# A change to a kernel

A Trainium2 kernel in raw Bass. Each change is traced through the code before it is run; then its result is given, and at the end why.

## The inputs

From the reference program:

~~~python
D_MODEL = 1024
BATCH = 1
SEQ = 256
DEPTH = 2
PLE_DIM = 256
GRID_W = 64
NA_HEADS = 8
NA_HEAD_DIM = 64
NA_ROWS = 8
NA_COLS = 16
NA_BAND = 2 * NA_COLS
NA_NCB = GRID_W // NA_COLS
NA_WIDTH = NA_HEADS * NA_HEAD_DIM
MLA_HEADS = 8
MLA_NOPE = 64
MLA_ROPE = 32
MLA_V = 64
MLA_Q_LORA = 768
MLA_KV_LORA = 256
MLA_WIDTH = MLA_HEADS * MLA_V
ROPE_THETA = 10000.0
Q_BLOCK = 128
N_IN = 3 * NA_WIDTH + MLA_Q_LORA + MLA_KV_LORA + MLA_ROPE + 2 * D_MODEL
D_FF = 2816
N_EXPERTS = 8
TOP_K = 2
D_FF_EXPERT = 3584
N_DENSE = (DEPTH + 1) // 2
N_MOE = DEPTH // 2
DEEPNORM_ALPHA = (2 * DEPTH) ** 0.25
DEEPNORM_BETA = (8 * DEPTH) ** -0.25
LN_EPS = 1e-5
RMS_EPS = 1e-6
MASK_VALUE = -1e30
DEPTH_2 = 1
HEAD_DIM = 64
N_HEADS_A = 4
N_HEADS_C = 4
N_HEADS_D = 4
CONV_CH = 4 * HEAD_DIM
CONV_K = 3
MIX_WIDTH = (N_HEADS_A + N_HEADS_C + N_HEADS_D) * HEAD_DIM + CONV_CH
N_GROUPS = MIX_WIDTH // HEAD_DIM
BLOCK = 128
CMP_LEN = 32
CMP_STRIDE = 16
CMP_HIDDEN = 256
SEL_BLOCK = 64
N_SELECT = 16
def setup_inputs(seed=0):
    out = dict(first_inputs(seed))
    for name, value in second_inputs(seed + 1).items():
        if name != "x":
            out[name + "_2"] = value
    return out
def setup_inputs(seed=0):
    import zlib
    import numpy as np
    out = dict(_drawn_inputs(seed))
    spreads = {}
    factors = {'b_gate': 8.0,
     'q_norm_g': 8.0,
     'w_uq': 2.714,
     'kv_norm_g': 8.0,
     'na_rpb': 8.0,
     'moe_b_router': 3.648,
     'b_gate_2': 8.0,
     'g_q_nsa_2': 8.0,
     'g_k_cmp_2': 8.0,
     'g_k_slc_2': 8.0,
     'g_k_win_2': 8.0,
     'pe_k_cmp_2': 7.783,
     'g_q_dil_2': 8.0,
     'g_k_dil_2': 8.0,
     'g_out_2': 3.729,
     'g_ffn_2': 4.663}
    for name, (base, spread) in spreads.items():
        noise = np.random.default_rng([zlib.crc32(name.encode()), seed]).standard_normal(out[name].shape)
        drawn = base * np.exp(spread * noise) if base else spread * noise
        out[name] = jnp.asarray(drawn.astype(out[name].dtype))
    for name, factor in factors.items():
        out[name] = (out[name] * factor).astype(out[name].dtype)
    return out
~~~

## The kernel

This version passes the check below. Parts that the changes do not touch are left out, as marked.

~~~python
from contextlib import ExitStack
import numpy as np
import concourse.bass as bass
from concourse import mybir
from concourse.alu_op_type import AluOpType as ALU
F32 = mybir.dt.float32
I32 = mybir.dt.int32
U32 = mybir.dt.uint32
ACT = mybir.ActivationFunctionType
AX_X = mybir.AxisListType.X
P = 128
SEQ = 256
QT = SEQ // P
D = 1024
DT = D // P
# ... lines 16 to 22 left out
MLA_H, NOPE, ROPE = 8, 64, 32
# ... lines 24 to 33 left out
EXPERTS, FFE = 8, 3584
FET = FFE // P
# ... lines 36 to 44 left out
               ("gta", 12), ("cvb", 256), ("cvc", 256), ("cvu", 256), ("qc", 256), ("kc", 256), ("vc", 256),
               ("qd", 256), ("kd", 256), ("vd", 256)):
    COL2[_n] = (_at, _w)
    _at += _w
# ... lines 49 to 56 stand in the diff
    for g in range(downs + 1):
        for _ in range(2):
            if p < pairs:
                out.append(("pair", p))
                p += 1
# ... lines 62 to 68 stand in the diff
CONST_W = {"ident": 128, "ones": 128, "flip": 128, "head_mean": 128, "before": 128, "from_here": 128,
           "cos": SEQ, "sin": SEQ, "turn": ROPE, "na_mask": GRID_W, "iota": 128, "iota8": 8,
           "one": 1, "ln_eps": 1, "rms_eps": 1}
CONST2_W = {"dist": QT * SEQ, "dist_dil": QT * SEQ, "times_dil": QT * SEQ, "past": QT * SEQ,
            "dist_cmp": QT * N_CMP, "vis_cmp": QT * N_CMP}
def offsets(widths):
    out, at = {}, 0
    for n, w in widths.items():
        out[n] = (at, at + w)
        at += w
    return out, at
# ... lines 80 to 86 left out
def shape_constants():
# ... lines 88 to 102 left out
    turn = np.zeros((ROPE, ROPE))
# ... lines 104 to 136 left out
def build(nc, t):
    with ExitStack() as ctx:
        def sb(name, shape, dt=F32):
            return ctx.enter_context(nc.sbuf_tensor(name, shape, dt))
        def sem(name):
            return ctx.enter_context(nc.semaphore(name))
# ... lines 143 to 147 left out
        arena_mla = sb("arena_mla", [P, 4096])
        arena_o = sb("arena_o", [P, 2048])
# ... lines 150 to 159 left out
        def cut(arena, widths):
            out, at = [], 0
            for w in widths:
                out.append(arena[:, at:at + w])
                at += w
            assert at <= arena.shape[1]
            return out
        def tiles(ap, n):
            return ap.rearrange("p (t s) -> p t s", t=n)
        def const(name):
            return consts[:, slice(*CONST_AT[name])]
        def param(name):
            return params[:, slice(*PARAM_AT[name])]
        q_na, k_na, v_na, v_mla = [tiles(a, n) for a, n in zip(cut(arena_gate, [1024] * 4), (4, 4, QT, QT))]
        gates = tiles(arena_gate[:, :], 2 * DT)
        ple_gate = gates[:, 0:DT, :]
        q_mla, k_mla = [tiles(a, MLA_H) for a in cut(arena_mla, [2048, 2048])]
        o_na, o_mla = [tiles(a, 4) for a in cut(arena_o, [1024, 1024])]
        na_bias = arena_bias[:, :].rearrange("p (h j c) -> p h j c", h=NA_H, j=BIAS_ROWS)
        lat, merged = work, work
        k_rope = probs[NOPE:MLA_QK, 0, 0, :]
        ff_h, ff_silu = cut(arena_mla, [2048, 1024])
# ... lines 182 to 197 stand in the diff
        grp, qa, kk, kca, vca = cut(arena_gate, [2048, 1024, 512, 256, 256])
        grp, qa, kk = tiles(grp, DT), tiles(qa, A_H), tiles(kk, 2)
        qkd, qc, kc, vc, vd, cvb, cvc = cut(arena_mla, [1024, 512, 512, 512, 512, 512, 512])
        qkd = tiles(qkd, 4)
        qc, kc, vc, vd, cvb, cvc = [tiles(a, 2) for a in (qc, kc, vc, vd, cvb, cvc)]
        gu, vs, vw, win_k, win_v, hid_k, hid_v, gate_l, gate_s, k_cmp, v_cmp, conv = cut(
            arena_o, [2 * (SEQ + 2), 128, 128, 16 * N_CMP, 16 * N_CMP, 2 * N_CMP, 2 * N_CMP, 24, 24, N_CMP, HD, 512])
        gu, vs, vw, hid_k, hid_v, conv = [tiles(a, 2) for a in (gu, vs, vw, hid_k, hid_v, conv)]
        win_k, win_v = [tiles(a, 16) for a in (win_k, win_v)]
# ... lines 207 to 214 left out
        onehot = tmp[:, 0, 0:64].rearrange("p (n t e) -> p n t e", n=4, t=QT)
        act_ps = [ctx.enter_context(nc.psum_tensor(f"act_ps{i}", [P, 512], F32)) for i in range(2)]
        dve_ps = [ctx.enter_context(nc.psum_tensor(f"dve_ps{i}", [P, 512], F32)) for i in range(2)]
# ... lines 218 to 220 left out
        def acc(j):
            return acc_ps[j // 2][:, (j % 2) * SEQ:(j % 2 + 1) * SEQ]
        x_loaded, consts_loaded = sem("x_loaded"), sem("consts_loaded")
        bias_loaded, bias_masked = sem("bias_loaded"), sem("bias_masked")
        const2_loaded = sem("const2_loaded")
        weights_here = [sem(f"weights_here{i}") for i in range(SLOTS)]
        act_tile_ready, act_tile_done = sem("act_tile_ready"), sem("act_tile_done")
        dve_tile_ready, dve_tile_done = sem("dve_tile_ready"), sem("dve_tile_done")
        down_used = sem("down_used")
        act_step, dve_step = sem("act_step"), sem("dve_step")
        squares_ready, x_ready, z_ready, normed = sem("squares_ready"), sem("x_ready"), sem("z_ready"), sem("normed")
        scores_ready, max_ready, exp_done = sem("scores_ready"), sem("max_ready"), sem("exp_done")
        probs_ready, probsT_ready, probsT_copied = sem("probs_ready"), sem("probsT_ready"), sem("probsT_copied")
        pv_ready, out_copied = sem("pv_ready"), sem("out_copied")
        routed, exp_gap, sel_ready, overflow_ready = sem("routed"), sem("exp_gap"), sem("sel_ready"), sem("overflow_ready")
# ... lines 236 to 242 stand in the diff
        gate_ready = sem("gate_ready")
        stick_scores, stick_masked, stick_log, stick_soft = (
            sem("stick_scores"), sem("stick_masked"), sem("stick_log"), sem("stick_soft"))
        stick_sums, stick_left, stick_attn, stick_pv, stick_out = (
            sem("stick_sums"), sem("stick_left"), sem("stick_attn"), sem("stick_pv"), sem("stick_out"))
        out_ready, out_stored = sem("out_ready"), sem("out_stored")
        def panel(w, c0, c1):
            return w[:, c0:c1].rearrange("(k p) n -> p k n", p=P)
        def halves(src):
            k, n = src.shape[1], src.shape[2]
            def dmas(slot):
                dst = slot[:, 0:k * n].rearrange("p (k n) -> p k n", k=k)
                h = k // 2
                return [(dst[:, 0:h, :], src[:, 0:h, :]), (dst[:, h:k, :], src[:, h:k, :])]
            return dmas
        def pair_block(w1, w3, p):
            def dmas(slot):
                return [(tiles(slot[:, i * 2048:(i + 1) * 2048], DT), panel(w, p * 256, (p + 1) * 256))
                        for i, w in enumerate((w1, w3))]
            return dmas
        def down_block(w2, g, f_tiles):
            f1 = min(4 * g + 4, f_tiles)
            return halves(w2[4 * g * P:f1 * P, :].rearrange("(f p) n -> p f n", p=P))
        def ple_block(l):
            def dmas(slot):
# ... lines 268 to 297 left out
        for names, what in (("qa vsa", "AAAADDAD"), ("kwa gta", "ADD"), ("cvb cvc", "AAAA"), ("cvu qc", "DDAA"),
                            ("kc vc", "AAD"), ("qd kd", "AAAA"), ("vd vd", "D")):
            first, last = names.split()
            plan += [(halves(panel(w, COL2[first][0], sum(COL2[last]))), what)]
        plan += [(halves(panel(t["w1_k_cmp"], 0, CMP_HID)), "A"), (halves(panel(t["w1_v_cmp"], 0, CMP_HID)), "A"),
                 (None, "DD" + "A" * 6 + "A" * 4)]
        plan += [(halves(panel(t["w_out_2"], 512 * i, 512 * (i + 1))), "DDDD") for i in range(2)]
        plan += [(None, "A")] + ffn_plan(t["w_gate_2"], t["w_up_2"], t["w_down_2"], FFT2)
        blocks, n = [], Counts()
        for dmas, what in plan:
            n.a, n.d, n.w = n.a + what.count("A"), n.d + what.count("D"), n.w + what.count("W")
            if dmas:
                blocks.append((dmas, {"A": (act_tile_ready, n.a), "D": (dve_tile_ready, n.d),
                                      "W": (down_used, n.w)}[what[-1]]))
        total = n
# ... lines 313 to 320 stand in the diff
        def add_job(**job):
            jobs.append(dict(dict(keys=SEQ, bias=None, slope=0.0, times=None, vis=None, gate=None, add=False), **job))
        for l in range(LAYERS):
            for h in range(NA_H):
                add_job(kind="na", q=q_na[rows(h), h // 2, :], k=k_na[rows(h), h // 2, :],
                        v=[v_na[:, i, h * HD:(h + 1) * HD] for i in range(QT)], out=o_na[rows(h), h // 2, :],
                        at=rows(h), bias=na_bias[:, h])
            for h in range(MLA_H):
                add_job(kind="mla", q=q_mla[0:MLA_QK, h, :], k=k_mla[0:MLA_QK, h, :],
                        v=[v_mla[:, i, h * HD:(h + 1) * HD] for i in range(QT)], out=o_mla[rows(h), h // 2, :],
                        at=rows(h))
        for h in range(A_H):
            into = dict(q=qa[0:HD, h, :], out=grp[rows(h), h // 2, :], at=rows(h), slope=SLOPES_A[h])
            add_job(kind="far", k=k_cmp[0:HD, :], v=[v_cmp[0:N_CMP, :]], keys=N_CMP, bias=const2["dist_cmp"],
                    vis=const2["vis_cmp"], gate=gate_s[:, :, h, 0], **into)
            add_job(kind="far", k=kk[0:HD, 0, :], v=[vs[:, i, :] for i in range(QT)], bias=const2["dist"],
                    gate=gate_s[:, :, h, 1], add=True, **into)
            add_job(kind="far", k=kk[0:HD, 1, :], v=[vw[:, i, :] for i in range(QT)], bias=const2["dist"],
                    gate=gate_s[:, :, h, 2], add=True, **into)
        for h in range(D_H):
            add_job(kind="far", q=qkd[rows(h), h // 2, :], k=qkd[rows(h), 2 + h // 2, :],
                    v=[vd[:, i, h * HD:(h + 1) * HD] for i in range(QT)], out=grp[rows(h), 6 + h // 2, :], at=rows(h),
# ... lines 343 to 347 left out
        def _(sp):
            def load(i):
                dmas, _ = blocks[i]
# ... lines 351 to 362 stand in the diff
                base = EXPERTS * turn
                for b in range(SLOTS):
                    if turn == 0:
                        sp.wait_ge(*blocks[before_moe - SLOTS + b][1])
                    else:
                        sp.wait_ge(*moe_used(MOE_BLOCKS - SLOTS + b, base - 1))
                    load_expert_block(0, b, base)
                def rest(e):
                    for b in range(SLOTS, MOE_BLOCKS):
                        sp.wait_ge(*moe_used(b - SLOTS, e + base))
                        load_expert_block(e, b, base)
                with sp.Fori(0, EXPERTS - 1) as e:
                    rest(e)
                    for b in range(SLOTS):
                        sp.wait_ge(*moe_used(MOE_BLOCKS - SLOTS + b, e + base))
                        load_expert_block(e + 1, b, base)
                rest(EXPERTS - 1)
            sp.dma_start(x[:, :, :], t["x"].rearrange("(k p) s -> p k s", p=P)).then_inc(x_loaded, 16)
            for i in range(before_moe):
                if i >= SLOTS:
                    sp.wait_ge(*blocks[i - SLOTS][1])
                load(i)
            load_experts(0)
# ... lines 386 to 393 stand in the diff
                else:
                    sp.wait_ge(*blocks[i - SLOTS][1])
                load(i)
            out_rows = t["out"].rearrange("(k p) s -> p k s", p=P)
            for b in range(4):
                sp.wait_ge(out_ready, b + 1)
                sp.dma_start(out_rows[:, 2 * b:2 * b + 2, :], x[:, 2 * b:2 * b + 2, :]).then_inc(out_stored, 16)
            sp.wait_ge(out_stored, 16 * 4)
        @block.gpsimd
        def _(pool):
            for l in range(LAYERS):
# ... lines 405 to 409 left out
                nc.gpsimd.tensor_tensor(flat, flat, mask, ALU.add).then_inc(bias_masked, 1)
        @block.tensor
        def _(pe):
# ... lines 413 to 430 left out
            def product(out, lhs, rhs, first=True, last=True):
                for k in range(len(lhs)):
                    m = nc.tensor.matmul(out, lhs[k], rhs[k], start=first and k == 0, stop=last and k == len(lhs) - 1)
                return m
            def cols(w, c0, c1):
                return [w[:, k, c0:c1] for k in range(w.shape[1])]
# ... lines 437 to 448 left out
            def norm_sum(matrix, src):
                product(act_bank()[:, 0:SEQ], [matrix] * len(src), src).then_inc(act_tile_ready, 1)
            def layer_norm(k):
                product(dve_bank()[:, 0:SEQ], [const("ones")] * DT, k_tiles(z)).then_inc(dve_tile_ready, 1)
                pe.wait_ge(squares_ready, k)
                norm_sum(const("ones"), k_tiles(work))
            def attention(first, count):
# ... lines 456 to 469 left out
                def turn(a):
# ... lines 471 to 480 left out
                def values(a):
# ... lines 482 to 487 left out
                    product(out, j["v"], [probsT[0:ks, a % 2, i, :] for i in range(len(j["v"]))]).then_inc(pv_ready, 1)
# ... lines 489 to 496 left out
            def swiglu(f_tiles, rhs):
                for kind, i in ffn_order(f_tiles):
# ... lines 499 to 507 left out
                    else:
                        f = min(4, f_tiles - 4 * i)
                        w = weights(f, D)
                        pe.wait_ge(dve_tile_done, h_first + 4 * i + f)
                        for j in range(DT):
                            for k in range(f):
                                m = nc.tensor.matmul(acc(j), w[:, k, j * P:(j + 1) * P], ff_h[:, i % 2, k, :],
                                                     start=(i == 0 and k == 0 and j % 2 == 0),
                                                     stop=(4 * i + k == f_tiles - 1), skip_group_check=True)
                        m.then_inc(down_used, 1)
# ... lines 518 to 568 stand in the diff
                if l:
                    pe.wait_ge(x_ready, 2 * l)
                xs = k_tiles(x)
                feature_tiles("A", weights(DT, 512), xs)
                feature_tiles("D", weights(DT, 512), xs)
                w = weights(DT, 512)
                for i in range(QT):
                    product(act_bank()[:, :], token_tiles(x, i), [w[:, k, :] for k in range(DT)])\
                        .then_inc(act_tile_ready, 1)
                for _ in range(2):
                    feature_tiles("D", weights(DT, 512), xs)
                w = weights(DT, ROPE)
                product(dve_bank()[NOPE:MLA_QK, 0:SEQ], cols(w, 0, ROPE), xs).then_inc(dve_tile_ready, 1)
                pe.wait_ge(normed, 2 * l + 1)
                norm_sum(const("ones"), k_tiles(z, QLT))
# ... lines 584 to 589 left out
                for h in range(MLA_H):
                    product(dve_bank()[0:NOPE, 0:SEQ], cols(w, h * P, h * P + NOPE), kv).then_inc(dve_tile_ready, 1)
# ... lines 592 to 599 left out
                    nc.tensor.matmul(dve_bank()[turned, :], const("turn")[turned, :], q_mla[turned, 2 * i:2 * i + 2, :],
                                     start=True, stop=True).then_inc(dve_tile_ready, 1)
                nc.tensor.matmul(dve_bank()[turned, 0:SEQ], const("turn")[turned, :], k_rope, start=True, stop=True)\
# ... lines 603 to 607 left out
                feature_tiles("D", weights(4, D), k_tiles(o_na, 4))
                feature_tiles("D", weights(4, D), k_tiles(o_mla, 4))
                pe.wait_ge(dve_tile_done, n.d)
                for _ in range(2):
                    feature_tiles("D", weights(DT, 512), k_tiles(merged))
# ... lines 613 to 620 left out
                feature_tiles("D", w, k_tiles(p_l, 2))
                if l == 0:
                    swiglu(FT, xs)
                else:
                    bank = dve_bank()
                    for i in range(QT):
                        m = product(bank[:, 8 * i:8 * i + 8], token_tiles(x, i),
                                    [param("router_w")[:, 8 * k:8 * k + 8] for k in range(DT)])
                    m.then_inc(dve_tile_ready, 1)
                    for i in range(QT):
                        for half in range(2):
                            bank = act_bank()
                            for k in range(4):
                                m = nc.tensor.transpose(bank[:, k * P:(k + 1) * P],
                                                        x[:, 4 * half + k, i * P:(i + 1) * P], const("ident"))
                            m.then_inc(act_tile_ready, 1)
                    for b in range(4):
# ... lines 638 to 653 stand in the diff
            norm_sum(const("ones"), k_tiles(work))
            pe.wait_ge(normed, 4 + 1)
            zs = k_tiles(z)
            def token_major(w, c0, width):
                bank = dve_bank()
                for i in range(QT):
                    m = product(bank[:, i * width:(i + 1) * width], token_tiles(z, i),
# ... lines 661 to 663 left out
            for h in range(A_H):
                product(act_bank()[0:HD, 0:SEQ], cols(w, h * HD, (h + 1) * HD), zs).then_inc(act_tile_ready, 1)
            for name in ("kca", "vca"):
                bank, c0 = dve_bank(), COL2[name][0]
# ... lines 668 to 671 left out
            product(act_bank()[0:HD, 0:SEQ], cols(w, c0, c0 + HD), zs).then_inc(act_tile_ready, 1)
            token_major(w, COL2["vsa"][0], HD)
            w = weights(DT, 140)
            product(act_bank()[0:HD, 0:SEQ], cols(w, 0, HD), zs).then_inc(act_tile_ready, 1)
# ... lines 676 to 679 left out
            feature_tiles("D", w[:, :, 0:256], zs)
# ... lines 681 to 686 left out
            for i, win in enumerate((win_k, win_v)):
                w = weights(16, CMP_HID)
                pe.wait_ge(windows_ready, i + 1)
                bank = act_bank()
# ... lines 691 to 696 left out
            product(dve_bank()[0:HD, 0:N_CMP], k_tiles(w2_k, 2), k_tiles(hid_k, 2)).then_inc(dve_tile_ready, 1)
            product(dve_bank()[0:N_CMP, 0:HD], k_tiles(hid_v, 2), k_tiles(w2_v, 2)).then_inc(dve_tile_ready, 1)
# ... lines 699 to 719 left out
            for h in range(C_H):
# ... lines 721 to 723 left out
                bank = score_ps[h % 2]
# ... lines 725 to 740 left out
                feature_tiles("D", weights(DT, 512), k_tiles(work))
            pe.wait_ge(squares_ready, 7)
            norm_sum(const("ones"), k_tiles(work))
# ... lines 744 to 747 left out
        def _(act):
# ... lines 749 to 754 left out
            def read(out, func, rows=slice(0, P), width=SEQ, **kw):
                bank = ready()
                nc.scalar.activation(out, bank[rows, 0:width], func, **kw).then_inc(act_tile_done, 1)
            def load_bias(l):
                r = t["na_rpb"][l]
                for h in range(NA_H):
                    for half in range(2):
# ... lines 762 to 764 left out
                        act.dma_start(na_bias[half * GRID_W:(half + 1) * GRID_W, h], src).then_inc(bias_loaded, 16)
# ... lines 766 to 773 left out
            def attention(first, count, at_exp=None):
# ... lines 775 to 786 left out
                def copy(a):
# ... lines 788 to 792 left out
                    nc.scalar.activation(probsT[0:ks, a % 2, 0:kt, :].rearrange("p t s -> p (t s)"),
                                         turn_ps[0:ks, 0:kt * SEQ], ACT.Copy).then_inc(probsT_copied, 1)
# ... lines 795 to 799 left out
                    if s >= 1:
                        copy(first + s - 1)
            def swiglu(f_tiles):
# ... lines 803 to 824 stand in the diff
            def load_const2():
                act.dma_start(arena_bias[:, 0:CONST2_N], t["consts2"]).then_inc(const2_loaded, 16)
                act.dma_start(arena_bias[:, CONST2_N:CONST2_N + 4 * HD], t["w2_cmp"]).then_inc(const2_loaded, 16)
            act.wait_ge(consts_loaded, 32)
            d_tiles = 0
            for l in range(LAYERS):
                for j in range(4):
                    read(q_na[:, j, :], ACT.Copy, scale=HD ** -0.5)
                for i in range(QT):
                    read(v_na[:, i, :], ACT.Copy, width=512)
# ... lines 835 to 853 left out
                else:
                    for i in range(QT):
                        for half in range(2):
                            read(x_tok[:, i, half * 512:(half + 1) * 512], ACT.Copy, width=512)
                    act.wait_ge(routed, 1)
                    nc.scalar.activation(route[:, 2:4], route[:, 0:2], ACT.Exp).then_inc(exp_gap, 1)
                    experts(0)
# ... lines 861 to 867 stand in the diff
            square(work[:, :, :], x[:, :, :], squares_ready)
            root(std[:, 0, :], 1.0 / D, "rms_eps")
            for h in range(A_H):
                read(qa[0:HD, h, :], ACT.Copy, rows=slice(0, HD))
            read(kk[0:HD, 0, :], ACT.Copy, rows=slice(0, HD))
            read(kk[0:HD, 1, :], ACT.Copy, rows=slice(0, HD))
            for out in (cvb, cvc):
                for j in range(2):
                    read(out[:, j, :], ACT.Copy)
            for j in range(2):
                read(qc[:, j, :], ACT.Copy, scale=HD ** -0.5)
            for j in range(2):
                read(kc[:, j, :], ACT.Copy)
# ... lines 881 to 905 left out
            nc.scalar.activation(work[:, :, :], work[:, :, :], ACT.Ln, bias=const("one")).then_inc(stick_log, 1)
# ... lines 907 to 920 left out
        def _(dve):
# ... lines 922 to 928 left out
            def step(ins):
                n.step += 1
                ins.then_inc(dve_step, 1)
                dve.wait_ge(dve_step, n.step)
# ... lines 933 to 936 left out
            def layer_norm(l, which):
                bank = ready()
# ... lines 939 to 953 left out
            def attention(first, count):
                def maxima(a):
# ... lines 956 to 958 left out
                    bank = score_ps[b]
# ... lines 960 to 970 left out
                    V.tensor_scalar(neg_max[:, b, :], rinv[:, b, :], -1.0, None, ALU.mult).then_inc(max_ready, 1)
# ... lines 972 to 992 left out
                def output(a):
# ... lines 994 to 996 left out
                    if j["add"]:
                        dve.wait_ge(out_copied, a)
                        V.tensor_tensor(j["out"], j["out"], src, ALU.add).then_inc(out_copied, 1)
# ... lines 1000 to 1013 left out
            def swiglu(f_tiles):
                for f in range(f_tiles):
                    bank = ready()
                    act_tiles(1)
                    V.tensor_tensor(ff_h[:, f // 4 % 2, f % 4, :], bank[:, 0:SEQ], ff_silu[:, f % 4, :], ALU.mult)\
                        .then_inc(dve_tile_done, 1)
            def router():
                bank = ready()
# ... lines 1022 to 1027 stand in the diff
                for i in range(QT):
                    V.max_index(idx[:, i, :], top[:, i, :], logits[:, i, :])
                V.tensor_tensor(route[:, 0:2], top[:, :, 1], top[:, :, 0], ALU.subtract).then_inc(routed, 1)
                dve.wait_ge(exp_gap, 1)
                step(V.tensor_copy(route[:, 8:12].rearrange("p (t n) -> p t n", n=2), idx[:, :, 0:2]))
                step(V.tensor_scalar(route[:, 4:6], route[:, 2:4], 1.0, None, ALU.add))
                step(V.reciprocal(route[:, 4:6], route[:, 4:6]))
                step(V.tensor_tensor(route[:, 6:8], route[:, 4:6], route[:, 2:4], ALU.mult))
                for i in range(QT):
                    for k in range(2):
                        at = route[:, 8 + 2 * i + k:9 + 2 * i + k]
                        V.tensor_scalar(onehot[:, k, i, :], const("iota8"), at, None, ALU.is_equal)
# ... lines 1040 to 1072 stand in the diff
                for j in range(4):
                    copy(k_na[:, j, :])
                for j in range(QLT + KVLT):
# ... lines 1076 to 1080 left out
                step(V.reciprocal(tmp[:, 1, :], tmp[:, 0, :]))
# ... lines 1082 to 1094 left out
                for i in range(MLA_H // 2):
                    bank = ready()
# ... lines 1097 to 1099 left out
                    V.tensor_tensor(q2, q2, tmp[rot, :, :], ALU.add).then_inc(dve_tile_done, 1)
                    dve.wait_ge(dve_tile_done, n.d)
                bank = ready()
# ... lines 1103 to 1110 left out
                for j in range(DT):
                    V.tensor_tensor(merged[:, j, :], ready()[:, 0:SEQ], gates[:, j, :], ALU.mult).then_inc(dve_tile_done, 1)
                for j in range(DT):
                    step(V.tensor_tensor(tmp[:, j % 2, :], ready()[:, 0:SEQ], gates[:, DT + j, :], ALU.mult))
                    V.tensor_tensor(merged[:, j, :], merged[:, j, :], tmp[:, j % 2, :], ALU.add).then_inc(dve_tile_done, 1)
# ... lines 1116 to 1122 left out
                for j in range(DT):
                    step(V.tensor_tensor(tmp[:, j % 2, :], ready()[:, 0:SEQ], ple_gate[:, j, :], ALU.mult))
                    V.scalar_tensor_tensor(z[:, j, :], x[:, j, :], ALPHA, tmp[:, j % 2, :], ALU.mult, ALU.add)\
# ... lines 1126 to 1128 left out
                    dve.wait_ge(down_used, -(-FT // 4))
                else:
                    router()
                    experts(0)
# ... lines 1133 to 1141 stand in the diff
                dve.wait_ge(z_ready, l + 1)
                layer_norm(l, 2)
            act_tiles(1)
            dve.wait_ge(x_ready, 4)
            V.memset(gu[:, :, 0:2], 0.0)
            V.tensor_scalar(g_q8[:, 0:1], param("g_q_nsa"), HD ** -0.5, None, ALU.mult)
            V.tensor_scalar(g_q8[:, 1:2], param("g_q_dil"), HD ** -0.5, None, ALU.mult)
# ... lines 1149 to 1153 left out
            bank = ready()
            V.tensor_tensor(gate_l.rearrange("p t h b -> p t (h b)"), tiles(bank[:, 0:24], QT),
                            param("b_gate_2").unsqueeze(1).to_broadcast([P, QT, 12]), ALU.add).then_inc(dve_tile_done, 1)
# ... lines 1157 to 1166 left out
            for j in range(2):
                V.tensor_tensor(gu[:, j, 2:2 + SEQ], ready()[:, 0:SEQ], cvc[:, j, :], ALU.mult).then_inc(dve_tile_done, 1)
            dve.wait_ge(dve_tile_done, n.d)
            cw = param("conv_w")
            for j in range(2):
                V.tensor_scalar(conv[:, j, :], gu[:, j, 0:SEQ], cw[:, j:j + 1], None, ALU.mult).then_inc(dve_step, 1)
                n.step += 1
            for k in (1, 2):
                dve.wait_ge(dve_step, n.step)
                for j in range(2):
                    V.scalar_tensor_tensor(conv[:, j, :], gu[:, j, k:k + SEQ], cw[:, 2 * k + j:2 * k + j + 1], conv[:, j, :],
                                           ALU.mult, ALU.add).then_inc(dve_step, 1)
                    n.step += 1
            dve.wait_ge(dve_step, n.step)
            V.tensor_tensor(grp[:, 2:4, :], conv[:, :, :], cvb[:, :, :], ALU.mult).then_inc(conv_done, 1)
# ... lines 1182 to 1205 left out
            V.scalar_tensor_tensor(work[:, :, :], z[:, :, :], 0.0, work[:, :, :], ALU.max, ALU.add).then_inc(stick_soft, 1)
# ... lines 1207 to 1219 left out
            for j in range(DT):
                V.tensor_tensor(x[:, j, :], x[:, j, :], ready()[:, 0:SEQ], ALU.add).then_inc(dve_tile_done, 1)
# ... lines 1222 to 1273 left out
~~~

## The check

Each version is built for the chip and then run in the instruction-level simulator with its race detector on. The run must end, and the outputs must be finite and agree with the reference within bounds. A version can fail by a data race, a semaphore race, a deadlock, NaN or inf, wrong values, a read of memory that it has not written, or a refusal by the build. The simulator fills memory that was never written with NaN and refuses most reads of bytes that still belong to an earlier tile.

## Change 1, to the kernel above

~~~diff
--- before.py
+++ after.py
@@ -49,8 +49,9 @@
 SLOPES = [2.0 ** -(i + 1) for i in range(A_H + D_H)]
 SLOPES_A, SLOPES_D = SLOPES[0::2], SLOPES[1::2]
 SLOTS, SLOT = 7, 4096
-PAIRS_E, DOWNS_E = FET // 2, FET // 4
-CAP = P
+GROUPS_E = FET // 4
+CAP = 96
+PASSES = -(-SEQ // CAP)
 def ffn_order(f_tiles):
     pairs, downs = f_tiles // 2, -(-f_tiles // 4)
     out, p = [], 0
@@ -62,7 +63,15 @@
         if g >= 1:
             out.append(("down", g - 1))
     return out
-MOE_ORDER = ffn_order(FET)
+def moe_order():
+    out = []
+    for g in range(GROUPS_E + 1):
+        if g < GROUPS_E:
+            out += [("w1", g), ("w3", g)]
+        if g >= 1:
+            out += [("w2", g - 1)]
+    return out
+MOE_ORDER = moe_order()
 MOE_BLOCKS = len(MOE_ORDER)
 assert MOE_BLOCKS % SLOTS == 0
 MOE_TURNS = MOE_BLOCKS // SLOTS
@@ -182,16 +191,14 @@
         ff_h = ff_h.rearrange("p (g f s) -> p g f s", g=2, f=4)
         ff_silu = tiles(ff_silu, 4)
         x_tok = arena_gate[:, 2048:4096].rearrange("p (t d) -> p t d", t=QT)
-        x_exp, moe_silu, moe_h, moe_y = cut(arena_mla, [1024, 512, 1024, 1024])
-        x_exp = x_exp.rearrange("p (k s) -> p k s", k=DT)
-        moe_silu = moe_silu.rearrange("p (b s) -> p b s", b=2)
+        GROUP_W = 4 * CAP
+        x_exp, moe_silu, moe_h, moe_y = cut(arena_mla, [DT * CAP, GROUP_W, 2 * GROUP_W, D])
+        x_exp = tiles(x_exp, DT)
         moe_h = moe_h.rearrange("p (g f s) -> p g f s", g=2, f=4)
-        pick, pick_gate, put_gate, pos, sel, gate_w = cut(arena_o, [256, 256, 256, 32, 16, 16])
-        pick = pick.rearrange("p (t s) -> p t s", t=QT)
-        pick_gate = pick_gate.rearrange("p (t s) -> p t s", t=QT)
-        pos = pos.rearrange("p (r t e) -> p r t e", r=2, t=QT)
-        sel = sel.rearrange("p (t e) -> p t e", t=QT)
-        gate_w = gate_w.rearrange("p (t e) -> p t e", t=QT)
+        pick, pick_gate, put_gate, routing = cut(arena_o, [QT * CAP, QT * CAP, SEQ, (PASSES + 2) * QT * (EXPERTS + 1)])
+        pick, pick_gate = tiles(pick, QT), tiles(pick_gate, QT)
+        routing = routing.rearrange("p (r t e) -> p r t e", r=PASSES + 2, t=QT)
+        pos, sel, gate_w = routing[:, 0:PASSES], routing[:, PASSES], routing[:, PASSES + 1]
         const2 = {n: arena_bias[:, a:b] for n, (a, b) in CONST2_AT.items()}
         for n in ("dist", "dist_dil", "times_dil", "past", "dist_cmp", "vis_cmp"):
             const2[n] = tiles(const2[n], QT)
@@ -236,7 +243,8 @@
         moe_here = [sem(f"moe_here{i}") for i in range(SLOTS)]
         moe_picked, moe_gathered, moe_x_ready, moe_put_ready = (
             sem("moe_picked"), sem("moe_gathered"), sem("moe_x_ready"), sem("moe_put_ready"))
-        moe_h_ready, moe_silu_done, moe_h_done = sem("moe_h_ready"), sem("moe_silu_done"), sem("moe_h_done")
+        moe_h1_ready, moe_h3_ready = sem("moe_h1_ready"), sem("moe_h3_ready")
+        moe_silu_done, moe_h_done, moe_put_turned = sem("moe_silu_done"), sem("moe_h_done"), sem("moe_put_turned")
         moe_down_used, moe_y_copied, moe_scattered = sem("moe_down_used"), sem("moe_y_copied"), sem("moe_scattered")
         windows_ready, heads_normed, conv_done = (
             sem("windows_ready"), sem("heads_normed"), sem("conv_done"))
@@ -313,8 +321,8 @@
         def moe_slot(b):
             return (before_moe + b) % SLOTS
         def moe_used(b, it):
-            kind, i = MOE_ORDER[b]
-            return (moe_h_ready, it * PAIRS_E + (i + 1)) if kind == "pair" else (moe_down_used, it * DOWNS_E + (i + 1))
+            kind, g = MOE_ORDER[b]
+            return {"w1": moe_h1_ready, "w3": moe_h3_ready, "w2": moe_down_used}[kind], it * GROUPS_E + (g + 1)
         jobs = []
         def rows(h):
             return slice(HD * (h % 2), HD * (h % 2) + HD)
@@ -351,12 +359,12 @@
                 for dst, src in dmas(ring[:, i % SLOTS, :]):
                     sp.dma_start(dst, src).then_inc(weights_here[i % SLOTS], 16)
             def load_expert_block(e, b, base):
-                kind, i = MOE_ORDER[b]
+                kind, g = MOE_ORDER[b]
                 slot = ring[:, moe_slot(b), :]
-                if kind == "pair":
-                    dmas = pair_block(t["moe_w1"][e], t["moe_w3"][e], i)(slot)
+                if kind == "w2":
+                    dmas = down_block(t["moe_w2"][e], g, FET)(slot)
                 else:
-                    dmas = down_block(t["moe_w2"][e], i, FET)(slot)
+                    dmas = halves(panel(t[f"moe_{kind}"][e], 4 * P * g, 4 * P * (g + 1)))(slot)
                 for dst, src in dmas:
                     sp.dma_start(dst, src).then_inc(moe_here[b % SLOTS], 16)
             def load_experts(turn):
@@ -386,8 +394,9 @@
             sp.wait_ge(overflow_ready, 1)
             more = sp.value_load(overflow[0:1, 0:1], min_val=0, max_val=1)
             with sp.If(more > 0):
-                load_experts(1)
-                sp.wait_ge(moe_down_used, 2 * EXPERTS * DOWNS_E)
+                for turn in range(1, PASSES):
+                    load_experts(turn)
+                sp.wait_ge(moe_down_used, PASSES * EXPERTS * GROUPS_E)
             for i in range(before_moe, len(blocks)):
                 if i < before_moe + SLOTS:
                     sp.wait_ge(*moe_used(MOE_BLOCKS - SLOTS + i - before_moe, EXPERTS - 1))
@@ -518,51 +527,56 @@
                         n.w += 1
             def experts(turn):
                 base = EXPERTS * turn
+                def gather(it):
+                    pe.wait_ge(moe_picked, it + turn + 1)
+                    for k in range(DT):
+                        m = product(act_ps[k // 4][:, (k % 4) * CAP:(k % 4 + 1) * CAP],
+                                    [x_tok[:, i, k * P:(k + 1) * P] for i in range(QT)], [pick[:, i, :] for i in range(QT)])
+                    m.then_inc(moe_gathered, 1)
+                def scatter(it):
+                    pe.wait_ge(moe_put_ready, it + turn + 1)
+                    pe.wait_ge(moe_y_copied, it + 1)
+                    for j in range(DT):
+                        m = nc.tensor.matmul(acc(j), moe_y[0:CAP, j * P:(j + 1) * P], put_gate[0:CAP, :], start=False,
+                                             stop=False, skip_group_check=True)
+                    m.then_inc(moe_scattered, 1)
+                if turn:
+                    pe.wait_ge(moe_y_copied, base + 1)
+                gather(base)
                 with pe.Fori(0, EXPERTS) as e:
                     it = e + base
-                    pe.wait_ge(moe_picked, it + 1)
-                    if turn == 0:
-                        pe.wait_ge(moe_h_done, it * PAIRS_E)
-                        pe.wait_ge(moe_y_copied, it)
-                    else:
-                        pe.wait_ge(moe_h_done, it * PAIRS_E)
-                        pe.wait_ge(moe_y_copied, it)
-                    for k in range(DT):
-                        product(act_ps[k // 4][:, (k % 4) * P:(k % 4 + 1) * P],
-                                [x_tok[:, i, k * P:(k + 1) * P] for i in range(QT)], [pick[:, i, :] for i in range(QT)])
-                    for i in range(QT):
-                        m = nc.tensor.transpose(dve_ps[0][:, i * P:(i + 1) * P], pick_gate[:, i, :], const("ident"))
-                    m.then_inc(moe_gathered, 1)
-                    pe.wait_ge(moe_x_ready, it + 1)
-                    for b, (kind, i) in enumerate(MOE_ORDER):
+                    pe.wait_ge(moe_x_ready, it + turn + 1)
+                    for b, (kind, g) in enumerate(MOE_ORDER):
                         pe.wait_ge(moe_here[b % SLOTS], 32 * (MOE_TURNS * it + (b // SLOTS + 1)))
                         slot = ring[:, moe_slot(b), :]
-                        if kind == "pair":
-                            if i >= 2:
-                                pe.wait_ge(moe_h_done, it * PAIRS_E + (i - 1))
-                            for half in range(2):
-                                w = tiles(slot[:, half * 2048:(half + 1) * 2048], DT)
-                                for j in range(2):
-                                    at = (2 * half + j) * P
-                                    m = product(act_ps[i % 2][:, at:at + P], cols(w, j * P, (j + 1) * P),
-                                                [x_exp[:, k, :] for k in range(DT)])
-                            m.then_inc(moe_h_ready, 1)
-                        else:
+                        if kind == "w2":
                             w = slot.rearrange("p (f n) -> p f n", f=4)
-                            pe.wait_ge(moe_h_done, it * PAIRS_E + (2 * i + 2))
-                            if i == 0:
-                                pe.wait_ge(moe_put_ready, it + 1)
+                            pe.wait_ge(moe_h_done, it * GROUPS_E + (g + 1))
+                            if g == GROUPS_E - 1:
+                                gather(it + 1)
                             for k in range(4):
                                 for half in range(2):
-                                    m = nc.tensor.matmul(dve_ps[half][:, :], moe_h[:, i % 2, k, :],
+                                    m = nc.tensor.matmul(dve_ps[half][0:CAP, :], moe_h[:, g % 2, k, :],
                                                          w[:, k, half * 512:(half + 1) * 512],
-                                                         start=(i == 0 and k == 0), stop=(i == DOWNS_E - 1 and k == 3))
+                                                         start=(g == 0 and k == 0), stop=(g == GROUPS_E - 1 and k == 3))
                             m.then_inc(moe_down_used, 1)
-                    pe.wait_ge(moe_y_copied, it + 1)
-                    for j in range(DT):
-                        m = nc.tensor.matmul(acc(j), moe_y[:, j * P:(j + 1) * P], put_gate, start=False, stop=False,
-                                             skip_group_check=True)
-                    m.then_inc(moe_scattered, 1)
+                        else:
+                            if g >= 1:
+                                pe.wait_ge(moe_silu_done if kind == "w1" else moe_h_done, it * GROUPS_E + g)
+                            w = tiles(slot, DT)
+                            bank = act_ps[kind == "w3"]
+                            for j in range(4):
+                                m = product(bank[:, j * CAP:(j + 1) * CAP], cols(w, j * P, (j + 1) * P),
+                                            [x_exp[:, k, :] for k in range(DT)])
+                            m.then_inc(moe_h1_ready if kind == "w1" else moe_h3_ready, 1)
+                            if (kind, g) == ("w1", 0):
+                                scatter(it)
+                                for i in range(QT):
+                                    m = nc.tensor.transpose(act_ps[1][0:CAP, GROUP_W:GROUP_W + P] if i else
+                                                            act_ps[0][0:CAP, GROUP_W:GROUP_W + P],
+                                                            pick_gate[:, i, :], const("ident"))
+                                m.then_inc(moe_put_turned, 1)
+                scatter(base + EXPERTS)
             pe.wait_ge(x_loaded, 16)
             pe.wait_ge(consts_loaded, 32)
             for l in range(LAYERS):
@@ -638,16 +652,17 @@
                         nc.tensor.matmul(acc_ps[b][:, :], const("cos")[0:NOPE, 0:P], consts[0:NOPE, 0:512], start=True, stop=True)
                     pe.wait_ge(sel_ready, 1)
                     bank = dve_bank()
-                    nc.tensor.matmul(bank[:, 0:8], const("before"), sel[:, 0, :], start=True, stop=True)
-                    product(bank[:, 8:16], [const("ones"), const("before")], [sel[:, i, :] for i in range(QT)])
-                    product(bank[:, 16:24], [const("ones")] * QT, [sel[:, i, :] for i in range(QT)])\
+                    nc.tensor.matmul(bank[:, 0:8], const("before"), sel[:, 0, 0:EXPERTS], start=True, stop=True)
+                    product(bank[:, 8:16], [const("ones"), const("before")], [sel[:, i, 0:EXPERTS] for i in range(QT)])
+                    product(bank[:, 16:24], [const("ones")] * QT, [sel[:, i, 0:EXPERTS] for i in range(QT)])\
                         .then_inc(dve_tile_ready, 1)
                     all_tiles_read()
                     experts(0)
                     pe.wait_ge(overflow_ready, 1)
                     more = pe.value_load(overflow[0:1, 0:1], min_val=0, max_val=1)
                     with pe.If(more > 0):
-                        experts(1)
+                        for turn in range(1, PASSES):
+                            experts(turn)
                 pe.wait_ge(z_ready, l + 1)
                 layer_norm(2 * l + 2)
             pe.wait_ge(squares_ready, 5)
@@ -803,22 +818,13 @@
                 for f in range(f_tiles):
                     read(ff_silu[:, f % 4, :], ACT.Silu)
             def experts(turn):
-                base = EXPERTS * turn
                 with act.Fori(0, EXPERTS) as e:
-                    it = e + base
-                    act.wait_ge(moe_gathered, it + 1)
-                    for half in range(2):
-                        m = nc.scalar.activation(x_exp[:, 4 * half:4 * half + 4, :].rearrange("p k s -> p (k s)"),
-                                                 act_ps[half][:, :], ACT.Copy)
-                    m.then_inc(moe_x_ready, 1)
-                    for i in range(PAIRS_E):
-                        act.wait_ge(moe_h_ready, it * PAIRS_E + (i + 1))
-                        nc.scalar.activation(moe_silu[:, i % 2, :], act_ps[i % 2][:, 0:256], ACT.Silu)\
-                            .then_inc(moe_silu_done, 1)
-                    act.wait_ge(moe_down_used, it * DOWNS_E + DOWNS_E)
-                    for half in range(2):
-                        m = nc.scalar.activation(moe_y[:, half * 512:(half + 1) * 512], dve_ps[half][:, :], ACT.Copy)
-                    m.then_inc(moe_y_copied, 1)
+                    it = e + EXPERTS * turn
+                    for g in range(GROUPS_E):
+                        act.wait_ge(moe_h1_ready, it * GROUPS_E + (g + 1))
+                        if g >= 1:
+                            act.wait_ge(moe_h_done, it * GROUPS_E + g)
+                        nc.scalar.activation(moe_silu, act_ps[0][:, 0:GROUP_W], ACT.Silu).then_inc(moe_silu_done, 1)
             act.dma_start(consts[:, :], t["consts"]).then_inc(consts_loaded, 16)
             act.dma_start(params[:, :], t["params"]).then_inc(consts_loaded, 16)
             load_bias(0)
@@ -861,7 +867,8 @@
                     act.wait_ge(overflow_ready, 1)
                     more = act.value_load(overflow[0:1, 0:1], min_val=0, max_val=1)
                     with act.If(more > 0):
-                        experts(1)
+                        for turn in range(1, PASSES):
+                            experts(turn)
                     d_tiles = d_ln + DT + 2 + 1
                 layer_norm(d_tiles)
             act.wait_ge(x_ready, 4)
@@ -1022,6 +1029,7 @@
                 V.tensor_tensor(logits, tiles(bank[:, 0:16], QT),
                                 param("router_b").unsqueeze(1).to_broadcast([P, QT, 8]), ALU.add).then_inc(dve_tile_done, 1)
                 dve.wait_ge(dve_tile_done, n.d)
+                step(V.memset(routing, 0.0))
                 for i in range(QT):
                     m = V.max(top[:, i, :], logits[:, i, :])
                 step(m)
@@ -1040,33 +1048,58 @@
                         m = V.tensor_scalar(onehot[:, 2 + k, i, :], const("iota8"), at,
                                             route[:, 4 + 2 * k + i:5 + 2 * k + i], ALU.is_equal, ALU.mult)
                 step(m)
-                V.tensor_tensor(gate_w, onehot[:, 2], onehot[:, 3], ALU.add)
-                V.tensor_tensor(sel, onehot[:, 0], onehot[:, 1], ALU.add).then_inc(sel_ready, 1)
+                V.tensor_tensor(gate_w[:, :, 0:EXPERTS], onehot[:, 2], onehot[:, 3], ALU.add)
+                V.tensor_tensor(sel[:, :, 0:EXPERTS], onehot[:, 0], onehot[:, 1], ALU.add).then_inc(sel_ready, 1)
                 act_tiles(4)
                 bank = ready()
-                V.tensor_copy(pos[:, 0], tiles(bank[:, 0:16], QT))
+                V.tensor_copy(pos[:, 0, :, 0:EXPERTS], tiles(bank[:, 0:16], QT))
                 V.tensor_reduce(route[:, 12:13], bank[:, 16:24], AX_X, ALU.max).then_inc(dve_tile_done, 1)
                 dve.wait_ge(dve_tile_done, n.d)
-                step(V.tensor_scalar(pos[:, 1], pos[:, 0], -float(CAP), None, ALU.add))
+                for r in range(1, PASSES):
+                    m = V.tensor_scalar(pos[:, r], pos[:, 0], -float(CAP * r), None, ALU.add)
+                step(m)
                 step(V.tensor_scalar(route[:, 13:14], route[:, 12:13], float(CAP), None, ALU.is_gt))
                 V.tensor_copy(overflow[:, :], route[:, 13:14]).then_inc(overflow_ready, 1)
             def experts(turn):
                 base = EXPERTS * turn
+                def picks(it, e):
+                    for i in range(QT):
+                        at = pos[:, turn, i, e]
+                        V.tensor_scalar(pick[:, i, :], const("iota")[:, 0:CAP], at, sel[:, i, e], ALU.is_equal, ALU.mult)
+                        m = V.tensor_scalar(pick_gate[:, i, :], const("iota")[:, 0:CAP], at, gate_w[:, i, e],
+                                            ALU.is_equal, ALU.mult)
+                    m.then_inc(moe_picked, 1)
+                def tokens(it):
+                    dve.wait_ge(moe_gathered, it + turn + 1)
+                    for half in range(2):
+                        m = V.tensor_copy(x_exp[:, 4 * half:4 * half + 4, :].rearrange("p k s -> p (k s)"),
+                                          act_ps[half][:, 0:GROUP_W])
+                    m.then_inc(moe_x_ready, 1)
+                if turn:
+                    dve.wait_ge(moe_scattered, base + turn)
+                V.memset(put_gate[0:CAP, :], 0.0).then_inc(moe_put_ready, 1)
+                V.memset(moe_y[0:CAP, :], 0.0).then_inc(moe_y_copied, 1) if turn == 0 else None
+                picks(base, slice(0, 1))
+                tokens(base)
                 with dve.Fori(0, EXPERTS) as e:
                     it = e + base
-                    dve.wait_ge(moe_gathered, it)
+                    dve.wait_ge(moe_put_turned, it + 1)
                     for i in range(QT):
-                        at = pos[:, turn, i, bass.ds(e, 1)]
-                        V.tensor_scalar(pick[:, i, :], const("iota"), at, sel[:, i, bass.ds(e, 1)], ALU.is_equal, ALU.mult)
-                        m = V.tensor_scalar(pick_gate[:, i, :], const("iota"), at, gate_w[:, i, bass.ds(e, 1)],
-                                            ALU.is_equal, ALU.mult)
-                    m.then_inc(moe_picked, 1)
-                    dve.wait_ge(moe_gathered, it + 1)
-                    V.tensor_copy(put_gate, dve_ps[0][:, 0:SEQ]).then_inc(moe_put_ready, 1)
-                    for i in range(PAIRS_E):
-                        dve.wait_ge(moe_silu_done, it * PAIRS_E + (i + 1))
-                        V.tensor_tensor(moe_h[:, i // 2 % 2, 2 * (i % 2):2 * (i % 2) + 2, :].rearrange("p f s -> p (f s)"),
-                                        act_ps[i % 2][:, 256:512], moe_silu[:, i % 2, :], ALU.mult).then_inc(moe_h_done, 1)
+                        m = V.tensor_copy(put_gate[0:CAP, i * P:(i + 1) * P], act_ps[i][0:CAP, GROUP_W:GROUP_W + P])
+                    m.then_inc(moe_put_ready, 1)
+                    picks(it + 1, bass.ds(e + 1, 1))
+                    for g in range(GROUPS_E):
+                        dve.wait_ge(moe_silu_done, it * GROUPS_E + (g + 1))
+                        dve.wait_ge(moe_h3_ready, it * GROUPS_E + (g + 1))
+                        if g >= 2:
+                            dve.wait_ge(moe_down_used, it * GROUPS_E + (g - 1))
+                        V.tensor_tensor(moe_h[:, g % 2].rearrange("p f s -> p (f s)"), act_ps[1][:, 0:GROUP_W], moe_silu,
+                                        ALU.mult).then_inc(moe_h_done, 1)
+                    tokens(it + 1)
+                    dve.wait_ge(moe_down_used, it * GROUPS_E + GROUPS_E)
+                    for half in range(2):
+                        m = V.tensor_copy(moe_y[0:CAP, half * 512:(half + 1) * 512], dve_ps[half][0:CAP, :])
+                    m.then_inc(moe_y_copied, 1)
             dve.wait_ge(consts_loaded, 32)
             dve.wait_ge(x_loaded, 16)
             for l in range(LAYERS):
@@ -1133,9 +1166,10 @@
                     dve.wait_ge(overflow_ready, 1)
                     more = dve.value_load(overflow[0:1, 0:1], min_val=0, max_val=1)
                     with dve.If(more > 0):
-                        experts(1)
-                        dve.wait_ge(moe_scattered, 2 * EXPERTS)
-                    dve.wait_ge(moe_scattered, EXPERTS)
+                        for turn in range(1, PASSES):
+                            experts(turn)
+                        dve.wait_ge(moe_scattered, PASSES * (EXPERTS + 1))
+                    dve.wait_ge(moe_scattered, EXPERTS + 1)
                 for b in range(4):
                     m = V.tensor_tensor(z[:, 2 * b:2 * b + 2, :], z[:, 2 * b:2 * b + 2, :], tiles(acc_ps[b][:, :], 2), ALU.add)
                 m.then_inc(z_ready, 1)
~~~

### Trace

1. Hunks in order.
 - CAP goes from 128 to 96; GROUPS_E = 7 and PASSES = 3. MOE_ORDER gives w1/w3/w2 blocks.
 - `x_exp`, `moe_silu`, `moe_h`, `moe_y`, `pick`, `pick_gate` and `put_gate` are recut; pos, sel and gate_w move into `routing`, with a ninth expert column.
 - Semaphores `moe_h1_ready`, `moe_h3_ready` and `moe_put_turned` replace `moe_h_ready`.
 - `moe_used`, `load_expert_block` and the loads of the overflow turns follow the new kinds.
 - PE: gather is prefetched, scatter is deferred, and transposes go to `act_ps` columns 384:512.
 - The router slices `sel`; overflow runs turns 1 and 2.
 - ACT keeps only Silu. DVE takes the token, y and put_gate copies. The router memsets `routing`. The final waits become multiples of 9.

2. Space and shapes. `arena_mla`: 768 + 384 + 768 + 1024 = 2944 of 4096 columns. `arena_o`: 192 + 192 + 256 + 5·2·9 = 90 gives 730 of 2048. A w1 block is 8·512 = 4096 columns, exactly one slot. `pick_gate[:, i, :]` is [128, 96], so its transpose is [96, 128], matching `act_ps[i][0:CAP, 384:512]`. No GpSimd or DMA operand is in PSUM. These fit.

3. Weight ring. MOE_ORDER has 7·3 = 21 blocks, so MOE_TURNS = 3 still holds. Each block makes two DMAs, 32 counts. Block b waits for `moe_used(b - SLOTS, ...)`: block 7 waits for w1 of group 0, h1 ≥ 8e+… in general it·7+1. The kinds and counts agree with `m.then_inc(moe_h1_ready if kind == "w1" else moe_h3_ready, 1)`. For turn 1 the base is 8 and the wait is on it = 7. The last overflow wait is 3·8·7 = 168, which PE reaches. The generic form "8e" above is wrong; the count is it·7 + (g+1).

4. Is the ninth column ever unwritten? `step(V.memset(routing, 0.0))` writes all 90 columns. The copy into pos touches 0:8. The `for r in range(1, PASSES)` loop writes both later passes, column 8 becoming -96 and -192. At e = 7, `bass.ds(e + 1, 1)` reads column 8, where sel and gate_w are 0, so the extra gather yields zeros. The column exists, so this is neither out of bounds nor NaN.

5. Handshake counts, turn 0. Before the loop DVE makes `moe_put_ready` = 1, `moe_y_copied` = 1, `moe_picked` = 1; PE gather(0) needs 1. At it = 0 scatter needs put ≥ 1 and y ≥ 1, both from memsets, and adds zero. At it = 3 scatter needs 4 and 4, produced at the end of it = 2. Final scatter(8) needs 9 and 9, and 1 + 8 gives both. Gathered, x_ready and scattered end at 9.
 Turn 1, base 8: gather(8) needs picked ≥ 10, which picks gives. Put needs 10, given by the new memset. y needs 9, already there; `moe_y` is finite and put_gate is zero. The final put wait, 16+1+1 = 18, is met. Turn 2 has scattered ≥ 18 before its memset. The final value 27 equals PASSES·9. No count starves.

6. Does any wait cycle exist at the loop's end? PE waits moe_h_done it·7+7, gathers, runs w2 of group 6. DVE after group 6 waits for gathered it+turn+2, copies, then waits down_used it·7+7. DVE's group 6 needs down_used it·7+5, from w2 of group 4, earlier on PE. No cycle.

7. SBUF reuse. `pick` and `pick_gate` are rewritten after `moe_put_turned` ≥ it+1; the gather and the transposes precede that increment on PE, and the Trainium skill (TensorE page) states that matmuls complete in program order. `put_gate` and `moe_y` are rewritten after scatter(it), which precedes the transposes. `moe_silu` is guarded by `act.wait_ge(moe_h_done, it * GROUPS_E + g)`; at g = 0 the chain through x_ready guards it. `moe_h` waits on down_used from g = 2, and at g = 0 and 1 the previous trip's final down_used wait covers it. All closed.

8. `dve_ps`: the next trip's first w2 waits for h_done of that trip, which DVE issues after its y copies. Closed, since scatter's `moe_y_copied` wait also stands before it.

9. PSUM bank `act_ps[0]`, it = 0. The w1 group 0 product writes columns 0:384 and increments h1 to 1. ACT waits only for h1 ≥ 1 and reads `act_ps[0][:, 0:GROUP_W]`. PE meanwhile runs `scatter(it)`, waiting for put ≥ 1 and y ≥ 1, then transposes into `act_ps[0][0:CAP, 384:512]`. Does anything order the Silu read before that transpose? The first `moe_silu_done` wait on PE is for w1 with g = 1, after the transposes. Scatter's waits concern DVE writes made before the Silu. Nothing orders the pair. Columns are disjoint, but the bank is the same and quadrants 0 to 2 are shared. The Trainium skill's PSUM page says two engines on one bank and quadrant collide whatever the columns.

10. PSUM bank `act_ps[1]`. After the i = 1 transpose PE raises `moe_put_turned` to 1. DVE then reads `act_ps[1][0:CAP, 384:512]` for put_gate. PE goes to w3 of group 0, waits only for its `moe_here` weights, since `if g >= 1` skips the other wait, and writes `act_ps[1][:, 0:384]`. DVE's read and PE's matmuls overlap with no order whenever the weights are present, as the ring normally makes them. The same conflict repeats at it = 4 and 7.
 DVE's read of `act_ps[0]` 384:512 also has no order against ACT's Silu read of 0:384: a third unordered pair.

11. Does the removed design show the missing discipline? Before, the transposes went to `dve_ps[0]`, and PE waited for `moe_x_ready` before any `act_ps` write; `dve_ps[0]` was not rewritten until `moe_put_ready`. That wait before w2 is gone, and scatter's waits come before the transposes, not after the copies.

12. Forecast. Values, counts and space all hold by the steps above. What is left is three same-bank pairs with no ordering semaphore, present in the first expert on every run. Byte ranges are disjoint, so a detector looking only at bytes would let them through; one that treats a PSUM bank as the unit should stop at the transpose against Silu or at w3 against the put_gate copy. A bank conflict is the expected first failure.

Verdict before the run: it fails with a data race (chance of passing: 24 in 100).

### Result

The version failed with a data race.

~~~text
PsumBankConflict: PSUM bank conflict (core 0): Activation READ(act_ps0) and the earlier PE WRITE(act_ps0) both use PSUM bank 0, partitions 0-31, and nothing orders them: the earlier instruction is PE instruction #2100 and engine Activation is only synchronized with PE instructions through #2091.
Prior Instruction I-3738 :  PE Matmult out=[dt.float32@act_ps0_set+384:[[512, 96], [1, 128]]] in=[dt.float32@consts_sb_set:[[1515, 128], [1, 128]], dt.float32@arena_o_set+192:[[2048, 128], [1, 96]]] start_tensor_calc=True stop_tensor_calc=True is_transpose=True tile_size=(128, 128) tile_position=(0, 0) 
Current Instruction I-7478 : ACT Activation wait:S[moe_h1_ready]>=R[Activation_tmp_7475] out=[dt.float32@arena_mla_set+768:[[4096, 128], [1, 384]]] in=[dt.float32@act_ps0_set:[[512, 128], [1, 384]], 0, 1, 0] func=ActivationFunctionType.Silu  update:S[moe_silu_done]++1
~~~

## Trying a fix

Step 9 found it: PE #2100 is the first transpose, into `act_ps0` from column 384, and the Silu's `moe_h1_ready` wait orders Activation only through PE #2091. Step 10 names the `act_ps[1]` and copy-against-Silu pairs. Both transposes need a bank free of all three: `dve_ps[0]`.

~~~diff
--- before.py
+++ after.py
@@ -573,6 +573,5 @@
                                 scatter(it)
                                 for i in range(QT):
-                                    m = nc.tensor.transpose(act_ps[1][0:CAP, GROUP_W:GROUP_W + P] if i else
-                                                            act_ps[0][0:CAP, GROUP_W:GROUP_W + P],
+                                    m = nc.tensor.transpose(dve_ps[0][0:CAP, i * P:(i + 1) * P],
                                                             pick_gate[:, i, :], const("ident"))
                                 m.then_inc(moe_put_turned, 1)
@@ -1086,5 +1085,5 @@
                     dve.wait_ge(moe_put_turned, it + 1)
                     for i in range(QT):
-                        m = V.tensor_copy(put_gate[0:CAP, i * P:(i + 1) * P], act_ps[i][0:CAP, GROUP_W:GROUP_W + P])
+                        m = V.tensor_copy(put_gate[0:CAP, i * P:(i + 1) * P], dve_ps[0][0:CAP, i * P:(i + 1) * P])
                     m.then_inc(moe_put_ready, 1)
                     picks(it + 1, bass.ds(e + 1, 1))
~~~

Before the transposes, `scatter(it)` waits for `moe_y_copied`, so the last read of `dve_ps[0]` is over. The first w2 waits for `moe_h_done`, which DVE raises after its `put_gate` copies. Activation never touches that bank here, and 256 of its 512 columns suffice. No count changes. The remaining risk is a second fault in the new handshakes or the overflow turns that the first message hid; their counts recount cleanly, so passing is likely. Chance of passing: 85 in 100.

The patched version passed the check.

The run confirms that the check accepts both transposes in `dve_ps[0]`; the patched version was not run on a chip. It cures the fault: `scatter`'s `moe_y_copied` wait, DVE's `moe_put_turned` wait and the first w2's `moe_h_done` wait already order that bank's users, so no wait is added and no overlap that the change sought is given up. Another place would be the kept `act_ps` columns with further waits on all three engines' accesses. Neither hunk was tested alone.

## Why change 1 failed

The deciding rule comes from the message and the Trainium skill's PSUM page: two engines on one bank and quadrant conflict, even on disjoint columns. Before the change the transposes went to `dve_ps[0]`, and `pe.wait_ge(moe_put_ready, it + 1)` held the first down block until DVE had copied them.

On a chip the page gives `PSUM_COLLISION`, status 1004, and mostly wrong data for a colliding reader when the accesses overlap in time. Whether they overlap in this kernel is not run.

The trace in hindsight. The forecast was right, and step 9 decided it.

Step 5: counts 4 and 4 "produced at the end of it = 2" is false for `moe_put_ready`. Its fourth increment comes near the start of that trip, before `picks`; only `moe_y_copied` rises at the end.

Step 11: "PE waited for `moe_x_ready` before any `act_ps` write" is false; the old gather products wrote `act_ps` ahead of that wait.

Step 12: "three same-bank pairs" is false. There is a fourth: beside its `moe_here` weights, `w1` with g = 1 waits only for `moe_silu_done`, so it is unordered with DVE's `act_ps[0]` copy.

The failing result settles the bank doubt: disjoint columns did not clear the pair. The pairs of step 10, and the fourth one, are absent from the patched version, since neither the transposes nor the `put_gate` copies touch `act_ps` there.

To carry over. When a transpose or other output moves into spare columns of a PSUM bank, list every access to that bank and quadrant, those of the writing engine included. Wherever such an access and the new write, or such an access and its later reader, are on different engines, find the semaphore wait that orders the two.
